# A change to a kernel

A Trainium2 kernel in Tile. Each change is traced through the code before it is run; then its result is given, and at the end why.

## The inputs

From the reference program:

~~~python
D_MODEL = 2048
BATCH = 1
SEQ = 256
DEPTH = 1
HEAD_DIM = 128
GDN_HEADS = 8
MOBA_HEADS = 8
GDN_WIDTH = GDN_HEADS * HEAD_DIM
MOBA_WIDTH = MOBA_HEADS * HEAD_DIM
MIX_WIDTH = GDN_WIDTH + MOBA_WIDTH
CONV_WIDTH = 4
GDN_CHUNK = 64
MOBA_BLOCK = 256
MOBA_TOPK = 3
MOBA_Q_CHUNK = 32
N_GROUPS = 4
EXPERTS_PER_GROUP = 8
N_EXPERTS = N_GROUPS * EXPERTS_PER_GROUP
TOPK_IN_GROUP = 2
D_EXPERT = 512
EXPERT_ROW_BLOCK = 128
RMS_EPS = 1e-6
NEG_INF = -1e30
IN_SPLITS = (GDN_WIDTH, GDN_WIDTH, GDN_WIDTH, GDN_WIDTH, GDN_HEADS, GDN_HEADS, MOBA_WIDTH, MOBA_WIDTH, MOBA_WIDTH)
IN_PROJ_WIDTH = 4 * GDN_WIDTH + 2 * GDN_HEADS + 3 * MOBA_WIDTH
kernel_name = 'hybrid_gdn_moba_hier_moe_block'
_drawn_inputs = setup_inputs
def setup_inputs(seed: int = 0) -> dict:
    key = jax.random.key(seed)
    ks = jax.random.split(key, 20)
    f32 = jnp.float32
    def nrm(k, shape, scale):
        return jax.random.normal(k, shape, f32) * scale
    x = nrm(ks[0], (BATCH, SEQ, D_MODEL), 1.0)
    norm_mix_w = 1.0 + nrm(ks[1], (DEPTH, D_MODEL), 0.02)
    w_in = nrm(ks[2], (DEPTH, D_MODEL, IN_PROJ_WIDTH), D_MODEL ** -0.5)
    gdn_conv_w = nrm(ks[3], (DEPTH, CONV_WIDTH, 3 * GDN_WIDTH), CONV_WIDTH ** -0.5)
    gdn_A_log = jnp.log(jax.random.uniform(ks[4], (DEPTH, GDN_HEADS), f32, 1.0, 16.0))
    dt = jnp.exp(jax.random.uniform(ks[5], (DEPTH, GDN_HEADS), f32, float(np.log(1e-3)), float(np.log(1e-1))))
    gdn_dt_bias = dt + jnp.log(-jnp.expm1(-dt))
    gdn_out_norm_w = 1.0 + nrm(ks[6], (DEPTH, HEAD_DIM), 0.02)
    moba_out_norm_w = 1.0 + nrm(ks[7], (DEPTH, HEAD_DIM), 0.02)
    w_out = nrm(ks[8], (DEPTH, MIX_WIDTH, D_MODEL), MIX_WIDTH ** -0.5)
    norm_ffn_w = 1.0 + nrm(ks[9], (DEPTH, D_MODEL), 0.02)
    w_router_group = nrm(ks[10], (DEPTH, D_MODEL, N_GROUPS), D_MODEL ** -0.5)
    b_router_group = nrm(ks[11], (DEPTH, N_GROUPS), 0.01)
    w_router_expert = nrm(ks[12], (DEPTH, D_MODEL, N_EXPERTS), D_MODEL ** -0.5)
    b_router_expert = nrm(ks[13], (DEPTH, N_EXPERTS), 0.01)
    w_expert_gate = nrm(ks[14], (DEPTH, N_EXPERTS, D_MODEL, D_EXPERT), D_MODEL ** -0.5)
    w_expert_up = nrm(ks[15], (DEPTH, N_EXPERTS, D_MODEL, D_EXPERT), D_MODEL ** -0.5)
    w_expert_down = nrm(ks[16], (DEPTH, N_EXPERTS, D_EXPERT, D_MODEL), D_EXPERT ** -0.5)
    norm_final_w = 1.0 + nrm(ks[17], (D_MODEL,), 0.02)
    return {'x': x, 'norm_mix_w': norm_mix_w, 'w_in': w_in, 'gdn_conv_w': gdn_conv_w,
            'gdn_A_log': gdn_A_log, 'gdn_dt_bias': gdn_dt_bias, 'gdn_out_norm_w': gdn_out_norm_w,
            'moba_out_norm_w': moba_out_norm_w, 'w_out': w_out, 'norm_ffn_w': norm_ffn_w,
            'w_router_group': w_router_group, 'b_router_group': b_router_group,
            'w_router_expert': w_router_expert, 'b_router_expert': b_router_expert,
            'w_expert_gate': w_expert_gate, 'w_expert_up': w_expert_up,
            'w_expert_down': w_expert_down, 'norm_final_w': norm_final_w}
def setup_inputs(seed=0):
    import zlib
    import numpy as np
    out = dict(_drawn_inputs(seed))
    spreads = {}
    factors = {'gdn_out_norm_w': 3.711,
     'b_router_group': 23.316,
     'norm_final_w': 7.977,
     'moba_out_norm_w': 3.942,
     'norm_ffn_w': 2.849,
     'b_router_expert': 8.0}
    for name, (base, spread) in spreads.items():
        noise = np.random.default_rng([zlib.crc32(name.encode()), seed]).standard_normal(out[name].shape)
        drawn = base * np.exp(spread * noise) if base else spread * noise
        out[name] = jnp.asarray(drawn.astype(out[name].dtype))
    for name, factor in factors.items():
        out[name] = (out[name] * factor).astype(out[name].dtype)
    return out
~~~

## The kernel

This version passes the check below. Parts that the changes do not touch are left out, as marked.

~~~python
import itertools
from contextlib import ExitStack
import concourse.bass as bass
import concourse.tile as tile
from concourse import mybir
from concourse._compat import with_exitstack
F32 = mybir.dt.float32
F32R = mybir.dt.float32r
BF = mybir.dt.bfloat16
I32 = mybir.dt.int32
AF = mybir.ActivationFunctionType
OP = mybir.AluOpType
AX = mybir.AxisListType
PSUM = bass.MemoryType.PSUM
DRAM = bass.MemoryType.DRAM
D = 2048
T = 256
HD = 128
NK = D // 128
NE = 32
EB, NATB = 8, 3
FE = 512
SL = 64
EPS = 1e-6
BIG = 1e30
NX, NA = 2, 5
FIRST = "x" * NX + "a" * NA + "mrm"
ROUND = "x" * NX + "a" * NA + "mm"
NQ = NE // 4
PFI, PF0 = 3, 1
XA, XB = 2, 4
WARM = (10, 2, 2)
HT, KQB, MKD = 4, 6, 0
LASTS = ((0, 0, 512), (1, 0, 512), (0, 512, 512), (1, 512, 512), (0, 1024, 512), (1, 1024, 512), (0, 1536, 512),
         (1, 1536, 256), (1, 1792, 256))
BS = 128 * 128 + 128
def bcast_rows(ap, offset, n, parts=128):
    return bass.AP(tensor=ap.tensor, offset=ap.offset + offset, ap=[[0, parts], [1, n]])
@with_exitstack
def tile_block(ctx, tc, x, norm_mix_w, w_in, conv_w, A_log, dt_bias, gonw, monw, w_out, nfw,
               w_rg, b_rg, w_re, b_re, w_g, w_u, w_d, nfinal, out, dbg=None):
    nc = tc.nc
    def dump(name, ap):
        if dbg is not None and name in dbg:
            nc.sync.dma_start(dbg[name], ap)
    pool = ctx.enter_context
    cst = pool(tc.tile_pool(name="cst", bufs=1))
    xp = pool(tc.tile_pool(name="xp", bufs=1))
    pp = pool(tc.tile_pool(name="pp", bufs=1, space=PSUM))
    drp = pool(tc.tile_pool(name="drp", bufs=1, space=DRAM))
    wxm = pool(tc.tile_pool(name="wxm", bufs=1, reuse_waits="tile"))
    rawp = pool(tc.tile_pool(name="rawp", bufs=1, reuse_waits="tile"))
    keep = pool(tc.tile_pool(name="keep", bufs=1, reuse_waits="tile"))
    lstk = ExitStack()
    late = lstk.enter_context(tc.tile_pool(name="late", bufs=1))
    ring = lstk.enter_context(tc.tile_pool(name="ring", bufs=1))
    xtp = pool(tc.tile_pool(name="xtp", bufs=1, side="right", reuse_waits="tile"))
    pre = ExitStack()
    prc = pre.enter_context(tc.tile_pool(name="prc", bufs=1, side="right"))
    order = ExitStack()
    order.enter_context(tc.manual_schedule())
    def ps_proj(name):
        return pp.tile([128, 512], F32, name=name, tag="pj", bufs=4)
    def ps_tmp(name):
        return pp.tile([128, 512], F32, name=name, tag="pt", bufs=4)
    xs = xp.tile([128, 2, D], F32, name="xs")
    xv = x.rearrange("o (b p) d -> (o p) b d", p=128)
    def load_x(c0, n):
        for b in range(2):
            nc.sync.dma_start(xs[:, b, c0:c0 + n], xv[:, b, c0:c0 + n])
    rn = xp.tile([16, 128], F32, name="rn")
    nc.sync.dma_start(rn, norm_mix_w.rearrange("o (c p) -> (o c) p", p=128))
    load_x(0, 512)
    di = prc.tile([128, 128], I32, name="di")
    nc.gpsimd.iota(di, pattern=[[1, 128]], base=0, channel_multiplier=-1)
    ident = cst.tile([128, 128], F32, name="ident")
    nc.vector.tensor_scalar(ident, di, 0.0, None, op0=OP.is_equal)
    mhalf = cst.tile([128, 16], F32, name="mhalf")
    nc.vector.memset(mhalf, -0.5)
    halves_ = prc.tile([128, 2, 8], F32, name="halves")
    nc.vector.memset(halves_[:, 0], 0.5)
    nc.vector.memset(halves_[:, 1], -0.5)
    ones1 = prc.tile([128, 1], F32, name="ones1")
# ... lines 84 to 86 left out
    nfe = cst.tile([128, 16], F32, name="nfe")
    colw = prc.tile([128, 114], F32, name="colw")
    nfr = prc.tile([128, 16], F32, name="nfr")
# ... lines 90 to 93 left out
    xt_ = [xtp.tile([128, 8, 2, T], F32R, name="xT", tag="xw", bufs=NX) for _ in range(2)]
    xh, xl = ([xt_[k // 8][:, k % 8, i] for k in range(NK)] for i in range(2))
    xhl = [xt_[k // 8][:, k % 8].rearrange("p a t -> p (a t)") for k in range(NK)]
    work = pre.enter_context(tc.tile_pool(name="work", bufs=1, side="right"))
    def wt(name, shape, tag=None, bufs=2, dt=F32):
        return work.tile(shape, dt, name=name, tag=tag or name, bufs=bufs)
# ... lines 100 to 107 left out
    aexp = prc.tile([128, 8], F32, name="aexp")
    dtb = prc.tile([128, 8], F32, name="dtb")
    wr = late.tile([128, NK, 36], F32, name="wr")
    brow = cst.tile([128, 36], F32, name="brow")
    tile_of = lambda k: slice(k // 8 * 1024 + k % 8, k // 8 * 1024 + k % 8 + 1017, 8)
    def later_loads():
        nc.sync.dma_start(aexp, bcast_rows(A_log, 0, 8))
        nc.sync.dma_start(dtb, bcast_rows(dt_bias, 0, 8))
        yield
        nc.sync.dma_start(wr[:, :, 0:4], w_rg.rearrange("o (k p) n -> (o p) k n", p=128))
        yield
        nc.sync.dma_start(wr[:, :, 4:36], w_re.rearrange("o (k p) n -> (o p) k n", p=128))
        yield
        nc.sync.dma_start(nfe.rearrange("p (h k) -> p h k", k=8), nfw.rearrange("o (h p k) -> (o p) h k", p=128, k=8))
        nc.sync.dma_start(brow[:, 0:4], bcast_rows(b_rg, 0, 4))
        nc.sync.dma_start(brow[:, 4:36], bcast_rows(b_re, 0, 32))
        yield
    ss = prc.tile([128, 2, 4], F32, name="ss")
    rr = prc.tile([128, 2], F32, name="rr")
    R = prc.tile([128, T], F32, name="R")
    def norm_steps():
        for q in range(4):
            for b in range(2):
                sq = wt("sq", [128, 512], "nat", NATB)
                xq = xs[:, b, q * 512:(q + 1) * 512]
                if (q + b) % 2 == 0:
                    nc.scalar.activation(sq, xq, AF.Square, accum_out=ss[:, b, q:q + 1])
                else:
                    nc.vector.scalar_tensor_tensor(sq, xq, 1.0, xq, op0=OP.mult, op1=OP.mult, accum_out=ss[:, b, q:q + 1])
                yield
# ... lines 138 to 150 left out
    def x_step(k):
        pt = ps_tmp("px")
        for b in range(2):
            nc.tensor.transpose(pt[:, b * 128:(b + 1) * 128], xs[:, b, k * 128:(k + 1) * 128], ident)
        nc.scalar.activation(xh[k], pt[:, 0:256], AF.Copy, scale=nmc(k))
        nc.vector.scalar_tensor_tensor(xl[k], pt[:, 0:256], nmc(k), xh[k].bitcast(F32),
                                       op0=OP.mult, op1=OP.subtract)
    GK, GQ, GV, GZ, MQ, MK, MV = 1024, 0, 2048, 3072, 4112, 5136, 6160
    chunks = [("gk", 0), ("gq", 0), ("gv", 0), ("gz", 0), ("mv", 0), ("gk", 1), ("gq", 1), ("gv", 1),
              ("mk", 0), ("mq", 0), ("mk", 1), ("gz", 1), ("mq", 1), ("mv", 1),
              ("wo", 0), ("wo", 1), ("wo", 2), ("wo", 3)]
    base = {"gk": GK, "gq": GQ, "gv": GV, "gz": GZ, "mk": MK, "mq": MQ, "mv": MV, "wo": 0}
    narrow = lambda n: 16 <= n < 16 * 14 and chunks[n // 16][0] in ("gk", "gq", "gv", "mk", "mq")
    raws, splits = {}, {}
    RAWB, SPB = 4, 6
    def load(n):
        kind, hf = chunks[n // 16]
        src = w_out if kind == "wo" else w_in
        c0, k0 = base[kind] + hf * 512, n % 16
        t = rawp.tile([128, 2, 512], F32, name="w_raw", tag="raw", bufs=RAWB)
        if n in (4, 6, 8):
# ... lines 172 to 178 left out
        v = src[0, k0 * 128:(k0 + 2) * 128, c0:c0 + 512].rearrange("(k p) c -> p k c", p=128)
        for i in (0, 1) if n == 0 else [slice(0, 2)]:
            nc.sync.dma_start(t[:, i], v[:, i])
        raws[n], raws[n + 1] = t[:, 0], t[:, 1]
    def split(n):
        hi = ring.tile([128, 512], F32R, name="w_hi", tag="hi", bufs=SPB)
        nc.scalar.copy(hi, raws[n])
        home, tag = ((keep, "ph"), (keep, "pl"), (ring, "lo"))[n % 3]
        lo = home.tile([128, 512], F32R, name="w_lo", tag=tag, bufs=SPB // 3)
        nc.vector.tensor_sub(lo, raws.pop(n), hi.bitcast(F32))
        splits[n] = (hi, lo)
    NT = 16 * len(chunks)
    ahead = [0, 0]
    def stream(n):
        while ahead[0] < min(NT, n + 2 * RAWB, 2 * n + 8):
            load(ahead[0])
            ahead[0] += 2
        while ahead[1] < min(NT, n + SPB - 1, 2 * n + 1):
            split(ahead[1])
            ahead[1] += 1
    def unit_T(pb, n):
        k = n % 16
        wh, wl = splits.pop(n)
        for c in range(4):
            o, cs = quarter(pb, c), slice(c * 128, (c + 1) * 128)
            nc.tensor.matmul(o, wh[:, cs], xh[k], start=(k == 0 and c % 2 == 0), stop=False, skip_group_check=True)
            nc.tensor.matmul(o, wh[:, cs], xl[k], start=False, stop=False, skip_group_check=True)
        for c in range(4):
            o, cs = quarter(pb, c), slice(c * 128, (c + 1) * 128)
            nc.tensor.matmul(o, wl[:, cs], xh[k], start=False, stop=(k == NK - 1), skip_group_check=True)
    def unit_W(pb, n):
        wh, wl = splits.pop(n)
        for w, x in ((wh, xhl), (wl, xh)):
            for i in range(2):
                k = n % 8 * 2 + i
                for c in range(2):
                    cs = slice(i * 256 + c * 128, i * 256 + (c + 1) * 128)
                    if w is wh:
                        nc.tensor.matmul(pb[c], wh[:, cs], xhl[k], start=(k == 0), stop=False, skip_group_check=True)
                    else:
                        nc.tensor.matmul(pb[c][:, 0:256], wl[:, cs], xh[k], start=False, stop=(k == NK - 1),
                                         skip_group_check=True)
    def unit_N(pb, n, ah, al):
        k = n % 16
        wh, wl = splits.pop(n)
        for b in range(2):
            bs = slice(b * 128, (b + 1) * 128)
            nc.tensor.matmul(pb[b], ah[:, bs], wh, start=(k == 0), stop=False)
            nc.tensor.matmul(pb[b], al[:, bs], wh, start=False, stop=False)
        for b in range(2):
            nc.tensor.matmul(pb[b], ah[:, b * 128:(b + 1) * 128], wl, start=False, stop=(k == NK - 1))
    tasks = []
    clock = [0]
    def push(gen, delay=0, tail=False):
        tasks.append([clock[0] + delay, gen, tail])
    def tick(budget=3):
        clock[0] += 1
        for t in list(tasks):
            if not budget:
                break
            if t[0] <= clock[0]:
                budget -= 1
                try:
                    t[0] = clock[0] + (next(t[1]) or GAP)
                except StopIteration:
                    tasks.remove(t)
    GAP = 2
    tri_ = wt("tri", [128, 2, 128], "E", EB)
    tri_le, tri_gt = tri_[:, 0], tri_[:, 1]
    stri_bf = cst.tile([128, 128], BF, name="stri_bf")
    ones_bf = cst.tile([128, 128], BF, name="ones_bf")
    NEGD = prc.tile([128, 384], F32, name="NEGD")
    iot = cst.tile([128, SL], F32, name="iot")
    dsc = cst.tile([128, 32], F32, name="dsc")
    idc = prc.tile([128, 8, 32], F32, name="idc")
    dY = drp.tile([1, 8 * BS], F32, name="dY")
    wbs = wt("wbs", [128, NK, 32], "E", EB, F32R)
    beta = prc.tile([128, 2, 8], F32, name="beta")
    negG = prc.tile([128, 2, 8], F32, name="negG")
    suf = prc.tile([128, 8], F32, name="suf")
    drow = drp.tile([2, 8, 2, 128], F32, name="drow")
    pba = ps_tmp("pba")
    fold = prc.tile([32, 16], F32, name="fold")
# ... lines 262 to 290 left out
    def ba_step(k):
        nc.tensor.matmul(pba[0:32, 0:256], wbs[:, k, :], xh[k], start=(k == 0), stop=False, skip_group_check=True)
        nc.tensor.matmul(pba[0:16, 0:256], wbs[:, k, 0:16], xl[k], start=False, stop=(k == NK - 1),
                         skip_group_check=True)
    def decay_task():
# ... lines 296 to 331 left out
        gg = prc.tile([128, 2, 8], F32, name="gg")
# ... lines 333 to 336 left out
        nc.tensor.matmul(pg[:, 0:16], tri_le, gg.rearrange("p b h -> p (b h)"), start=True, stop=True,
                         skip_group_check=True)
        nc.tensor.matmul(pg[:, 16:24], tri_gt, gg[:, 0], start=False, stop=True, skip_group_check=True)
        rows = prc.tile([128, 2, 8, 2], F32, name="rows")
        nc.vector.tensor_copy(rows[:, 1], pg[:, 0:16].rearrange("p (b h) -> p h b", b=2))
# ... lines 342 to 347 left out
        rsb = prc.tile([32, 128], F32, name="rsb")
        nc.scalar.copy(rsb, pr[:32, 0:128])
        yield
        nc.sync.dma_start(drow.rearrange("a h b t -> (a h b) t"), rsb)
        push(decay(0), 3)
    E, decayed = {}, set()
    def decay(hf):
# ... lines 355 to 377 left out
    def quarter(pb, h):
        return pb[h // 2][:, (h % 2) * 256:(h % 2) * 256 + 256]
    def conv_silu(q, c0, dst):
        cc = [wt("cc", [128, 2, T], "E", EB) for _ in range(2)]
        ss_, ts = [c[:, 0] for c in cc], [c[:, 1] for c in cc]
        for i in range(2):
            if len(q[i]) == 1:
                nc.vector.tensor_mul(ss_[i], q[i][0], R)
                nc.vector.scalar_tensor_tensor(ts[i], q[i][0], cw(3, c0 + i), R, op0=OP.mult, op1=OP.mult)
            else:
                nc.scalar.copy(ts[i], q[i][1])
        if len(q[0]) > 1:
            yield 1
            for i in range(2):
                nc.vector.tensor_add(ss_[i], q[i][0], ts[i])
                nc.vector.tensor_mul(ss_[i], ss_[i], R)
                nc.vector.tensor_scalar(ts[i], ss_[i], cw(3, c0 + i), None, op0=OP.mult)
        yield 2
        for tap in (2, 1, 0):
            s = 3 - tap
            for i in range(2):
                nc.vector.scalar_tensor_tensor(ts[i][:, s:T], ss_[i][:, 0:T - s], cw(tap, c0 + i), ts[i][:, s:T],
                                               op0=OP.mult, op1=OP.add)
        yield 2
        for i in range(2):
            nc.scalar.activation(dst(i), ts[i], AF.Silu)
        yield 1
    def pair_of(pb, sub):
        if len(pb) == 2 and sub is None:
            return [(b[:, 0:256], b[:, 256:512]) for b in pb]
        return [(quarter(pb, 2 * sub + i),) for i in range(2)]
    kq, bv, zs, pss, YY, scaled, summed = {}, {}, {}, {}, {}, set(), []
    rk2 = [prc.tile([128, 4, 2], F32, name=f"rk2{hf}") for hf in range(2)]
    bq = [prc.tile([128, 2, 4, 2], F32, name=f"bq{hf}") for hf in range(2)]
    def qk_task(hf, la, parts_):
        c0 = base["gk"] if la == 0 else base["gq"]
        for sub, q in parts_:
            def dst(i):
                if la == 0:
                    kq[4 * hf + 2 * sub + i] = wt("kq", [128, 2, T], "kq", KQB)
                return kq[4 * hf + 2 * sub + i][:, la]
            yield from conv_silu(q, c0 // 128 + 4 * hf + 2 * sub, dst)
            sqs = []
            for i in range(2):
                s2 = wt("s2", [128, T], "s2", 4)
                nc.scalar.activation(s2, kq[4 * hf + 2 * sub + i][:, la], AF.Square)
                sqs.append(s2)
            yield 2
            if la == 0 and sub == 0:
                pss[hf] = ps_tmp("pss")
            for i in range(2):
                for b in range(2):
                    c = ((2 * sub + i) * 2 + la) * 2 + b
                    nc.tensor.matmul(pss[hf][:, c:c + 1], sqs[i][:, b * 128:(b + 1) * 128], ones1,
                                     start=(la + sub + i + b == 0), stop=True, skip_group_check=True)
            summed.append((hf, la, sub))
        if sub == 0:
            return
        assert (hf, la, 0) in summed
        if la == 0:
            return
        rk = wt("rk", [128, 2, 4, 2], "rk", 1)
        psv = pss[hf][:, 0:16].rearrange("p (h a b) -> p a h b", h=4, a=2)
        nc.vector.tensor_scalar(rk[:, 0], psv[:, 0], EPS, None, op0=OP.add)
        nc.vector.tensor_scalar(rk[:, 1], psv[:, 1], EPS, float(HD), op0=OP.add, op1=OP.mult)
        nc.vector.reciprocal(rk2[hf], rk[:, 0])
        nc.gpsimd.tensor_tensor(bq[hf].rearrange("p a h b -> p a (h b)"), rk.rearrange("p a h b -> p a (h b)"), halves_,
                                op=OP.pow)
        yield 4
        nc.vector.tensor_mul(bq[hf][:, 0], bq[hf][:, 0], beta[:, :, 4 * hf:4 * hf + 4].rearrange("p b h -> p h b"))
        scaled.add(hf)
        yield 1
        for h in range(6):
            if h < 4:
                H = 4 * hf + h
                while H not in decayed:
                    yield 1
                e = E[H]
                p0 = ps_tmp("pA0")
                nc.tensor.matmul(p0, kq[H][:, 0, 0:128], kq[H].rearrange("p a t -> p (a t)"), start=True, stop=True)
                e0 = e[:, 0:4].rearrange("p s t -> p (s t)")
                nc.vector.scalar_tensor_tensor(e0, p0, rk2[hf][:, h, 0:1], e0, op0=OP.mult, op1=OP.mult)
                p1 = ps_tmp("pA1")
                p1v = p1[:, 0:256].rearrange("p (a t) -> p a t", a=2)
                nc.tensor.matmul(p1v, kq[H][:, 0, 128:256], kq[H][:, :, 128:256], start=True, stop=True)
                nc.vector.scalar_tensor_tensor(e[:, 4:6], p1v, rk2[hf][:, h, 1:2], e[:, 4:6], op0=OP.mult, op1=OP.mult)
            if h >= 2:
                nc.sync.dma_start(square(dU[hf], h - 2), E[4 * hf + h - 2][:, 0:5:4])
            yield 1
        yield 2
        side.append(inverse(hf))
    side = []
    def side_step():
        if side:
            try:
                next(side[0])
            except StopIteration:
                side.pop(0)
    def inverse(hf):
        UB = wt("UB", [128, 32, 32], "nat", NATB)
        for g in range(4):
            nc.sync.dma_start(UB[32 * g:32 * g + 32], blocks(dU[hf], 0, 32))
        YB = wt("YB", [128, 8, 32], "YB", 1)
        nc.vector.tensor_copy(YB, idc)
        for _ in range(6):
# ... lines 483 to 493 left out
        for g in range(4):
            nc.sync.dma_start(blocks(dY, 8 * 128 * g, 8), YB[32 * g:32 * g + 32])
        push(heads(hf), 3)
    def heads(hf):
        for h in range(4):
            y = wt("YY", [128, 2, 2, 128], "YY", 4)
            YY[4 * hf + h] = y
            nc.sync.dma_start(y[:, 1], square(dY, h))
            push(head_task(4 * hf + h), 5)
            yield 1
    dU = [drp.tile([1, 8 * BS], F32, name=f"dU{hf}") for hf in range(2)]
    def square(t, h):
        return bass.AP(tensor=t.tensor, offset=t.offset + 2 * h * BS, ap=[[128, 128], [BS, 2], [1, 128]])
    def blocks(t, off, rows):
        return bass.AP(tensor=t.tensor, offset=t.offset + off, ap=[[BS // 4, 32], [128, rows], [1, 32]])
    def v_task(hf, parts_):
        for sub, q in parts_:
            vs = {}
            def dst(i):
                vs[i] = wt("vT", [128, T], "s2", 4)
                return vs[i]
            yield from conv_silu(q, base["gv"] // 128 + 4 * hf + 2 * sub, dst)
            yield 1
            while hf not in scaled:
                yield 1
            for i in range(2):
                h = 2 * sub + i
                H = 4 * hf + h
                pv = ps_tmp("pv")
                bv[H] = wt("bv", [128, 2, 128], "bv", 5)
                for b in range(2):
                    nc.tensor.transpose(pv[:, b * 128:(b + 1) * 128], vs[i][:, b * 128:(b + 1) * 128], ident)
                for b in range(2):
                    nc.scalar.activation(bv[H][:, b], pv[:, b * 128:(b + 1) * 128], AF.Copy, scale=bq[hf][:, 0, h, b:b + 1])
                yield 1
    def z_evac(hf, pb):
        z = wt("zs", [128, 2, 512], "nat", NATB)
        for b in range(2):
            nc.scalar.activation(z[:, b], pb[b], AF.Silu, scale=rr[:, b:b + 1])
        for h in range(4):
            zs[4 * hf + h] = z[:, :, h * 128:(h + 1) * 128]
    def out_head(og, h, wcol):
        pt = ps_tmp("pto")
        for b in range(2):
            nc.tensor.transpose(pt[:, b * 128:(b + 1) * 128], og[:, b], ident)
        mh, ml = mx["h", h // 8][:, h % 8], mx["l", h // 8][:, h % 8]
        nc.scalar.activation(mh, pt[:, 0:256], AF.Copy, scale=wcol)
        nc.vector.scalar_tensor_tensor(ml, pt[:, 0:256], wcol, mh.bitcast(F32),
                                       op0=OP.mult, op1=OP.subtract)
    done = [0]
    def head_task(H):
        e, y = E[H], YY[H]
        L0, A0, L1, A1 = e[:, 0:2], e[:, 2:4], e[:, 4], e[:, 5]
        U = [L0[:, 0], L1]
        nc.vector.transpose(y[:, 0].rearrange("p b t -> p (b t)"), y[:, 1].rearrange("p b t -> p (b t)"))
        ZT = wt("ZT", [128, 2, 64], "ZT", 4)
        for n in (32, 64):
# ... lines 551 to 557 left out
            for i, (a, c) in enumerate(lows):
                if i:
                    nc.vector.tensor_copy(ZT[c, :, 0:n], pzv[c, :, 0:n])
                else:
                    nc.scalar.copy(ZT[c, :, 0:n], pzv[c, :, 0:n])
            yield
# ... lines 564 to 592 left out
        nc.tensor.matmul(po[:, 0:128], A0[:, 0], u[:, 0], start=True, stop=True, skip_group_check=True)
        nc.tensor.matmul(po[:, 128:256], A0[:, 1], u[:, 0], start=False, stop=False, skip_group_check=True)
        nc.tensor.matmul(po[:, 128:256], A1, u[:, 1], start=False, stop=True, skip_group_check=True)
        og = wt("og", [128, 2, 128], "og", 4)
        so = wt("so", [128, 2], "so", 6)
        rq = bq[H // 4][:, 1, H % 4]
        for b in range(2):
            nc.scalar.activation(og[:, b], po[:, b * 128:(b + 1) * 128], AF.Square, scale=rq[:, b:b + 1],
                                 accum_out=so[:, b:b + 1])
        yield 1
        nc.vector.tensor_scalar(so, so, 1.0 / HD, EPS, op0=OP.mult, op1=OP.add)
        nc.gpsimd.tensor_tensor(so, so, mhalf[:, 0:2], op=OP.pow)
        yield 1
        nc.vector.tensor_mul(so, so, rq)
        for b in range(2):
            nc.vector.scalar_tensor_tensor(og[:, b], po[:, b * 128:(b + 1) * 128], so[:, b:b + 1], zs[H][:, b],
                                           op0=OP.mult, op1=OP.mult)
        yield
        out_head(og, H, gocol)
        done[0] += 1
        if done[0] == 4:
            push(decay(1), 1)
    PT, rs, mvv = {}, {}, {}
    scale = HD ** -0.5
    def mkq_task(hf, la, parts_):
        for sub, q in parts_:
            for i in range(2):
                H = 8 + 4 * hf + 2 * sub + i
                if la == 0:
                    kq[H] = wt("mkq", [128, 2, T], "kq", KQB)
                m = kq[H][:, la]
                nc.scalar.copy(m, q[i][1])
            yield 1
            for i in range(2):
                m = kq[8 + 4 * hf + 2 * sub + i][:, la]
                nc.vector.tensor_add(m, q[i][0], m)
                nc.vector.tensor_mul(m, m, R)
            yield 1
        mk_done.append((hf, la, sub))
        if la and sub:
            assert all((hf, i, j) in mk_done for i in range(2) for j in range(2))
            push(att_task(hf), 1)
    mk_done = []
    def att_task(hf):
        halves = ((0, slice(0, 128)), (1, slice(128, 384)))
        mxs = {}
        for h in range(6):
            if h < 4:
                H = 4 * hf + h
                k_, q_ = kq[8 + H][:, 0], kq[8 + H][:, 1]
                ps = ps_tmp("psc")
                nc.tensor.matmul(ps[:, 0:128], q_[:, 0:128], k_[:, 0:128], start=True, stop=True, skip_group_check=True)
                nc.tensor.matmul(ps[:, 128:384], q_[:, 128:256], k_, start=False, stop=True, skip_group_check=True)
                PT[H] = wt("sP", [128, 2, 384], "E", EB)
                s = PT[H][:, 0]
                nc.vector.scalar_tensor_tensor(s, NEGD, -(2.0 ** -(H + 1)) / scale, ps[:, 0:384],
                                               op0=OP.mult, op1=OP.add)
                m = wt("mx", [128, 2], "so", 6)
                for b, sl in halves:
                    nc.vector.reduce_max(m[:, b:b + 1], s[:, sl], axis=AX.X)
                nc.vector.tensor_scalar(m, m, -scale, None, op0=OP.mult)
                mxs[h] = m
            if 1 <= h < 5:
                H = 4 * hf + h - 1
                s = PT[H][:, 0]
                rs[H] = wt("smx", [128, 2], "smx", 5)
                for b, sl in halves:
                    nc.scalar.activation(s[:, sl], s[:, sl], AF.Exp, bias=mxs[h - 1][:, b:b + 1], scale=scale,
                                         accum_out=rs[H][:, b:b + 1])
            if h >= 2:
                H = 4 * hf + h - 2
                pt = ps_tmp("ptp")
                for c in range(3):
                    nc.tensor.transpose(pt[:, c * 128:(c + 1) * 128], PT[H][:, 0, c * 128:(c + 1) * 128], ident)
                nc.scalar.copy(PT[H][:, 1], pt[:, 0:384])
# ... lines 668 to 670 left out
    def mix_done(hf):
        half[hf] += 1
        if half[hf] == 2:
            push(pv_task(hf, 2 - hf), 2 - hf)
    def mv_evac(hf, pb):
        mvv[hf] = wt("mv", [128, 2, 512], "nat", NATB)
        for b in range(2):
            nc.scalar.activation(mvv[hf][:, b], pb[b], AF.Copy, scale=rr[:, b:b + 1])
    def pv_task(hf, gap):
        pos, ogs, sos = {}, {}, {}
        for h in range(8):
            if h < 4:
                H = 4 * hf + h
                v_ = mvv[hf][:, :, h * 128:(h + 1) * 128]
                P = PT[H][:, 1]
                po = ps_tmp("pmo")
                nc.tensor.matmul(po[:, 0:128], P[:, 0:128], v_[:, 0], start=True, stop=True, skip_group_check=True)
                nc.tensor.matmul(po[:, 128:256], P[:, 128:256], v_[:, 0], start=False, stop=False,
                                 skip_group_check=True)
                nc.tensor.matmul(po[:, 128:256], P[:, 256:384], v_[:, 1], start=False, stop=True,
                                 skip_group_check=True)
                og = wt("mog", [128, 2, 128], "og", 4)
# ... lines 693 to 712 left out
    def keep_warm(n):
        pw = ps_tmp("pw")
        for _ in range(n):
            nc.tensor.matmul(pw[:, 0:128], ident, ident, start=True, stop=True)
# ... lines 717 to 719 left out
    def column_steps():
        pc = ps_tmp("pc")
        nc.tensor.transpose(pc[:, 0:98], r0[:98], ident[:98, :98])
        nc.tensor.transpose(pc[:, 128:144], r1, ident[:16, :16])
        nc.vector.tensor_copy(colw[:, 0:98], pc[:, 0:98])
        nc.vector.tensor_copy(nfr, pc[:, 128:144])
        yield
        nc.scalar.copy(wbs[:, :, 0:16], wba)
        nc.vector.tensor_sub(wbs[:, :, 16:32], wba, wbs[:, :, 0:16].bitcast(F32))
        yield
    while ahead[0] < 8:
        load(ahead[0])
        ahead[0] += 2
# ... lines 733 to 740 left out
    for n in range(16 * 14):
        kind, hf = chunks[n // 16]
        k = n % 16
        if k == 0 or k == 8 and narrow(n):
            pb = [ps_proj("pj0"), ps_proj("pj1")]
        if XB <= n + XA < NK:
# ... lines 747 to 750 left out
        stream(n)
        if kind in ("gz", "mv"):
            unit_N(pb, n, xh[k], xl[k])
        elif narrow(n):
            unit_W(pb, n)
        else:
            unit_T(pb, n)
        if n >= 2:
            next(columns, None)
        if 6 <= n < NK + 6:
            ba_step(n - 6)
        if n >= 6:
            next(more_loads, None)
        if n == 0:
            for i in range(2):
                t = wxm.tile([128, 2, NK // 2, T], F32R, name="mhl", tag="wm", bufs=2)
                mx["h", i], mx["l", i] = t[:, 0], t[:, 1]
        if n >= 6:
            next(consts, None)
        side_step()
        tick()
        if n == NK + 6:
            push(decay_task())
        if k == 15 or k == 7 and narrow(n):
            if kind in ("gz", "mv"):
                parts_ = None
            elif narrow(n):
                parts_ = [(k // 8, pair_of(pb, None))]
            else:
                parts_ = [(sub, pair_of(pb, sub)) for sub in range(2)]
            if kind in ("gk", "gq"):
                push(qk_task(hf, int(kind == "gq"), parts_))
            elif kind == "gv":
                push(v_task(hf, parts_))
            elif kind == "gz":
                z_evac(hf, pb)
            elif kind in ("mk", "mq"):
                push(mkq_task(hf, int(kind == "mq"), parts_), MKD if (kind, hf) == ("mk", 0) else 0)
            else:
                mv_evac(hf, pb)
                mix_done(hf)
    r2 = cst.tile([128, 2], F32, name="r2")
    s2p = cst.tile([128, 2, 4], F32, name="s2p")
    prt = ps_tmp("prt")
    prv = prt[:, 0:72].rearrange("p (b n) -> p b n", b=2)
    def transpose_x2(k, pt):
        for b in range(2):
            nc.tensor.transpose(pt[:, b * 128:(b + 1) * 128], xs[:, b, k * 128:(k + 1) * 128], ident)
        return pt
    def route(k, xt):
        for b in range(2):
            nc.tensor.matmul(prv[:, b], xt[:, b * 128:(b + 1) * 128], wr[:, k], start=(k == 0 and b == 0),
                             stop=(k == NK - 1), skip_group_check=True)
    def last_columns(pb):
        for c0 in (1536, 1792):
            for b in range(2):
                sl = slice(c0, c0 + 256)
                nc.vector.tensor_add(xs[:, b, sl], xs[:, b, sl], pb[b][:, c0 - 1536:c0 - 1280])
        xt = {k: ring.tile([128, 512], F32, name="xt4", tag="hi", bufs=SPB)[:, 0:256] for k in range(12, 16)}
        pt = {k: transpose_x2(k, (ps_proj if k % 2 else ps_tmp)("px2"))[:, 0:256] for k in range(12, 16)}
        sl = slice(1536, 2048)
        nc.scalar.activation(pb[0], xs[:, 0, sl], AF.Square, accum_out=s2p[:, 0, 3:4])
        for k in range(12, 16):
            if k % 2:
                nc.scalar.copy(xt[k], pt[k])
            else:
                nc.vector.tensor_copy(xt[k], pt[k])
            route(k, xt[k])
        nc.vector.scalar_tensor_tensor(pb[1], xs[:, 1, sl], 1.0, xs[:, 1, sl], op0=OP.mult, op1=OP.mult,
                                       accum_out=s2p[:, 1, 3:4])
    def residual(c, pb):
        n = 512
        for c0 in range(c * 512, (c + 1) * 512, n):
            for b in range(2):
                nc.vector.tensor_add(xs[:, b, c0:c0 + n], xs[:, b, c0:c0 + n], pb[b][:, c0 - c * 512:c0 - c * 512 + n])
        for b in range(2):
            nc.scalar.activation(pb[b], xs[:, b, c * 512:(c + 1) * 512], AF.Square, accum_out=s2p[:, b, c:c + 1])
    def router_task(c):
        xts = {}
        for k in range(4 * c, 4 * c + 6):
            if k < 4 * c + 4:
                pt = transpose_x2(k, ps_tmp("px2"))
                xts[k] = late.tile([128, T], F32, name="xt", bufs=3)
                if k % 2:
                    nc.scalar.copy(xts[k], pt[:, 0:256])
                else:
                    nc.vector.tensor_copy(xts[k], pt[:, 0:256])
            if k > 4 * c + 1:
                route(k - 2, xts[k - 2])
            yield 1
    def kind_from(n):
        return itertools.islice(itertools.chain(FIRST, itertools.cycle(ROUND)), n, None)
    wx, ready, used = {"x": []}, [], [0]
    def raw_tiles(n):
        return [rawp.tile([128, 2, 512], F32, name="acc", tag="raw", bufs=RAWB) for _ in range(n)]
    def next_kind():
        used[0] += 1
        return next(kind_from(used[0] - 1))
    def wslot(kind):
        if kind == "r":
            return raw_tiles(4)
        if kind == "x":
            if len(wx["x"]) < NX:
                ts = [xtp.tile([128, 4096], F32, name="wx", tag="xw", bufs=NX)]
            else:
                ts = wx["x"][-NX:][:1]
            wx["x"] += ts
        elif kind == "a":
            ts = [wx["a"].tile([128, 4096], F32, name="we", tag="we", bufs=NA)]
        else:
            ts = [wxm.tile([128, 4096], F32, name="wm", tag="wm", bufs=2)]
        return [t.rearrange("p (k c) -> p k c", c=512) for t in ts]
    def fetch(srcs):
        ks = [next_kind() for _ in srcs]
        yield ks[0]
        a, b = [wslot(k) for k in ks]
        steps = [(i / len(ts), j, t, src[:, i * 8 // len(ts):(i + 1) * 8 // len(ts)])
                 for j, (ts, src) in enumerate(zip((a, b), srcs)) for i, t in enumerate(ts)]
        for i, (_, j, t, v) in enumerate(sorted(steps, key=lambda s: s[:2])):
            if i:
                yield ks[j]
            nc.sync.dma_start(t, v)
        yield [[ts[i * len(ts) // 8][:, i % (8 // len(ts))] for i in range(8)] for ts in (a, b)]
    def quad_loads(g):
        es = range(4 * g, 4 * g + 4)
# ... lines 876 to 880 left out
        if g == NQ - 1:
            rooms = {}
            for pr, c0, n in LASTS:
# ... lines 884 to 888 left out
                for j, ts in enumerate(rooms[pr]):
                    vs = [t.rearrange("p k c -> p (k c)").rearrange("p (f c) -> p f c", c=1024)[:, :, c0 % 1024:c0 % 1024 + n]
                          for t in ts]
                    m = 4 // len(ts)
                    for i, v in enumerate(vs):
                        src = w_d[0, es[2 * pr + j], i * m * 128:(i + 1) * m * 128, c0:c0 + n]
                        nc.sync.dma_start(v, src.rearrange("(f p) c -> p f c", p=128))
                    out.append([vs[f // m][:, f % m] for f in range(4)])
                yield out
            return
        for es2 in (es[:2], es[2:]):
            for half in range(2):
                yield from fetch([w_d[0, e, half * 256:(half + 1) * 256, :]
                                  .rearrange("(p k) c -> p k c", k=2).rearrange("p k (i c) -> p (k i) c", c=512)
                                  for e in es2])
    gen = [0, quad_loads(0)]
    asked = [next(gen[1])]
    def load_step():
        if asked[0] is None:
            gen[0] += 1
            gen[1] = quad_loads(gen[0])
            next(gen[1])
        t = next(gen[1])
        while t is not None and not isinstance(t, str):
            ready.append(t)
            t = next(gen[1], None)
        asked[0] = t
    def weights():
        while not ready:
            load_step()
        return ready.pop(0)
    def pieces(name, shape):
        return [keep.tile(shape, F32R, name=name + c, tag="p" + c, bufs=SPB // 3) for c in "hl"]
    def parts(half, h, engine=nc.vector):
        src = xs[:, :, half * 1024:(half + 1) * 1024].rearrange("p b (i k) -> p b k i", k=8)[:, :, 2 * h:2 * h + 2]
        hi, lo = pieces("x", [128, 2, 2, 128])
        nc.scalar.copy(hi, src)
        engine.tensor_sub(lo, src, hi.bitcast(F32))
        return hi, lo
    due, first_parts = 0, []
    for n in range(16 * 14, NT):
# ... lines 930 to 933 left out
        unit_N(pb, n, mx["h", n % 16 // 8][:, n % 8], mx["l", n % 16 // 8][:, n % 8])
        tick(3)
        if n % 16 == 15:
            if c < 3:
                residual(c, pb)
                push(router_task(c), 2, True)
            else:
                while tasks:
                    tick(8)
                last_columns(pb)
        if "a" not in wx and all(t[2] for t in tasks):
            pre.close()
            wx["a"] = pool(tc.tile_pool(name="wxa", bufs=1, side="right", reuse_waits="tile"))
        else:
            may = {"x": n >= 16 * 14 + PF0, "a": "a" in wx, "m": n >= NT - 7, "r": False}
            if may[asked[0]] and n >= due:
                due = max(due, n - 4) + (PFI if asked[0] == "x" else 2 * PFI)
                load_step()
        if n in (NT - 5, NT - 2):
            first_parts.append(parts(0, len(first_parts)))
    dump("x2", xs)
    lstk.close()
    ep = pool(tc.tile_pool(name="ep", bufs=1, reuse_waits="tile"))
    st = lambda n, shape, dt=F32: ep.tile(shape, dt, name=n)
    def one_hots(g):
        oh = ep.tile([128, 2, 4, SL], F32R, name="oh", bufs=1)
        for b in range(2):
            nc.vector.tensor_tensor(oh[:, b], iot[:, None, :].to_broadcast([128, 4, SL]),
                                    slot[:, b, 4 * g:4 * g + 4, None].to_broadcast([128, 4, SL]), op=OP.is_equal)
        return oh
    def to_hidden(ph, k0):
        hT = ep.tile([128, 2, 4 * SL], F32, name="hT", bufs=HT)
        nc.vector.tensor_tensor(hT, ph.rearrange("p (k s) -> p k s", k=2),
                                nfe[:, k0:k0 + 2, None].to_broadcast([128, 2, 4 * SL]), op=OP.mult)
        return hT
    def gather(oh, half, h, xp=None):
        ph = ps_tmp("ph")
        hi, lo = xp or parts(half, h)
        for w in (hi, lo):
            for b in range(2):
                for i in range(2):
                    nc.tensor.matmul(ph[:, i * 256:(i + 1) * 256], w[:, b, i],
                                     oh[:, b].rearrange("p e s -> p (e s)"), start=(w is hi and i + b == 0),
                                     stop=(w is lo and b == 1), skip_group_check=True)
        return to_hidden(ph, 8 * half + 2 * h)
    def hidden(pgu, half, hT, h, pr, ws):
        for i in range(2):
            kk = 2 * h + i
            for j in range(2):
                c0 = (2 * pr + j) * SL
                nc.tensor.matmul(pgu[j * SL:(j + 1) * SL], hT[:, i, c0:c0 + SL], ws[j][kk],
                                 start=(half + kk == 0), stop=(half == 1 and kk == 7))
    def banks():
        return [[ps_proj("pgate"), ps_proj("pup")] for _ in range(2)]
    def first_part():
        oh, pgu = one_hots(0), banks()
        ws = weights()
        hTs = [gather(oh, 0, h, first_parts[h]) for h in range(2)]
        more = [parts(0, h) for h in range(2, 4)]
        for h in range(4):
            if h == 2:
                hTs += [gather(oh, 0, i, more[i - 2]) for i in range(2, 4)]
            hidden(pgu[0][0], 0, hTs[h], h, 0, ws)
        return oh, hTs, pgu
    while 2 * len(ready) < len(FIRST):
        load_step()
    nc.vector.reduce_sum(r2, s2p, axis=AX.X)
# ... lines 1001 to 1011 left out
    def first_max(src, shape, mx, oh, one):
        idx = dsc[:, 32 - shape[-1]:32]
        idx = (idx[:, None, :] if len(shape) == 3 else idx[:, None, None, :]).to_broadcast(shape)
        nc.vector.reduce_max(mx, src, axis=AX.X)
        yield
# ... lines 1017 to 1032 left out
    def count(i, o):
        M = Mi[i]
        nc.vector.tensor_mul(M.rearrange("p b (g e) -> p b g e", e=8), o, ogb)
        nc.tensor.matmul(pq[:, 0:32], stri_bf, M[:, 0], start=(i == 0), stop=(i == 1), skip_group_check=True)
        nc.tensor.matmul(pq[:, 32:64], ones_bf, M[:, 0], start=False, stop=False, skip_group_check=True)
        nc.tensor.matmul(pq[:, 32:64], stri_bf, M[:, 1], start=False, stop=(i == 1), skip_group_check=True)
        for b in range(2):
            nc.tensor.matmul(pn[:, 0:32], ones_bf, M[:, b], start=(i == 0 and b == 0), stop=(i == 1 and b == 1))
    second = first_max(em, E8, m2, o2, eone)
    next(second)
# ... lines 1043 to 1049 left out
    slot = st("slot", [128, 2, 32])
# ... lines 1051 to 1055 left out
    GM = GMr[:, :, 0:32]
# ... lines 1057 to 1083 left out
    GO = st("GO", [128, 2, 32])
# ... lines 1085 to 1089 left out
    def overflow(n, noh):
        room = [wslot(next_kind())[0][:, 0:4] for _ in range(2)]
        with tc.For_i(0, n, 1):
            nc.vector.tensor_copy(noh, noh)
            cur = ep.tile([128, 1], F32, name="ov_cur")
            nc.vector.reduce_max(cur, key, axis=AX.X)
            oh = ep.tile([128, 32], F32, name="ov_oh")
            nc.vector.tensor_scalar(oh, key, cur, None, op0=OP.is_equal)
            go = ep.tile([128, 2], F32, name="ov_go")
            gs = ep.tile([128, 2, 32], F32, name="ov_gs")
# ... lines 1100 to 1103 left out
            ei = ep.tile([1, 1], I32, name="ov_ei")
# ... lines 1105 to 1126 left out
            for b in range(2):
                hg = ep.tile([128, 512], F32, name="hg")
# ... lines 1129 to 1133 left out
                hgT.append(ep.tile([128, 4, 128], F32, name="hgT", bufs=2))
# ... lines 1135 to 1145 left out
    def acc(b, c0, n=512):
        return wx["acc"][2 * b + c0 // 1024][:, c0 // 512 % 2, c0 % 512:c0 % 512 + n]
    def quad(g, last):
# ... lines 1149 to 1151 left out
        for half in range(2):
            nxt = []
            for i in range(2):
                for pr in range(2):
# ... lines 1156 to 1158 left out
                    for h in range(4):
                        hidden(pgu[pr][i], half, hTs[h], h, pr, ws)
                        if i + pr == 2 and half == 0:
                            nxt.append(gather(oh, 1, h))
            hTs = nxt
            if half == 0:
                for pr in range(2):
# ... lines 1166 to 1172 left out
                    GT.append(ep.tile([128, 2, 128], F32R, name="GT", bufs=2))
                    nc.scalar.copy(GT[pr].rearrange("p b t -> p (b t)"), pgt[:, 0:256])
                    sl.append(ep.tile([128, 2], F32, name="sl", bufs=4))
# ... lines 1176 to 1181 left out
        for pr in range(2):
            hg = ep.tile([128, 512], F32, name="hg")
# ... lines 1184 to 1186 left out
            for f in range(4):
                f0 = f // 2 * 256 + f % 2
                nc.tensor.transpose(pht[:, f * 128:(f + 1) * 128],
                                    hg[:, f * 128:f * 128 + 128] if last else hg[:, f0:f0 + 255:2], ident)
            hgT.append(ep.tile([128, 4, 128], F32, name="hgT", bufs=2))
            nc.scalar.copy(hgT[pr].rearrange("p f s -> p (f s)"), pht)
        if not last and g < NQ - 2:
            noh = one_hots(g + 1)
            nhT = [gather(noh, 0, h) for h in range(4)]
        if g == 0:
            wx["acc"] = raw_tiles(4)
        def split_y(pr, n, py):
            yh, yl = (t[:, 0:n] for t in pieces("y", [128, 512]))
            nc.scalar.activation(yh, py[:, 0:n], AF.Copy, scale=sl[pr][:, 1:2])
            nc.vector.scalar_tensor_tensor(yl, py[:, 0:n], sl[pr][:, 1:2], yh.bitcast(F32), op0=OP.mult, op1=OP.subtract)
            return yh, yl
        def combine(pr, c0, n, ys, then=None):
            for b in range(2):
                pc = ps_tmp("pcm")
                for i, y in enumerate(ys):
                    m = GT[pr][:, b]
                    nc.tensor.matmul(pc[:, 0:n], m if len(ys) == 2 else m.bitcast(F32), y, start=(i == 0),
                                     stop=(i == len(ys) - 1))
                nc.vector.tensor_add(acc(b, c0, n), acc(b, c0, n) if g + pr else xs[:, b, c0:c0 + n], pc[:, 0:n])
                if then:
                    then(b, c0, n, pc)
        for pr in range(0 if last else 2):
            py = [ps_proj(f"py{c}") for c in range(4)]
            for f in range(4):
# ... lines 1216 to 1223 left out
        if not last:
            if g < NQ - 2:
                start.append((noh, nhT, None))
            return
        fnb = [ep.tile([128, 512], F32, name="fnb", tag="hT", bufs=HT) for _ in range(4)]
# ... lines 1229 to 1232 left out
        fixed.enter_context(tc.manual_schedule())
        parts_ = [(pr, c0 + o, min(n, 512), o) for pr, c0, n in LASTS for o in range(0, n, 512)]
        sums = [p for p in parts_ if p[0]]
        sf = cst.tile([128, 2, len(sums)], F32, name="sf")
        rf = cst.tile([128, 2], F32, name="rf")
        fn = lambda c0, n: fnb[c0 // 512][:, c0 % 512:c0 % 512 + n]
        late_cols = [p[1] for p in sums[-2:]]
        def norm_part(b, c0, n, pc):
            i = [p[1] for p in sums].index(c0)
            if b and c0 == late_cols[-1]:
                nc.vector.scalar_tensor_tensor(pc[:, 0:n], acc(b, c0, n), 1.0, acc(b, c0, n), op0=OP.mult, op1=OP.mult,
                                               accum_out=sf[:, b, i:i + 1])
            else:
                nc.scalar.activation(pc[:, 0:n], acc(b, c0, n), AF.Square, accum_out=sf[:, b, i:i + 1])
            if c0 not in late_cols:
                nc.vector.tensor_mul(acc(b, c0, n), acc(b, c0, n), fn(c0, n))
        held = None
        for pr, c0, n, o in parts_:
# ... lines 1251 to 1257 left out
            if c0 == late_cols[-1]:
                y = ep.tile([128, 512], F32, name="hg")[:, 0:n]
                nc.scalar.activation(y, py[:, 0:n], AF.Copy, scale=sl[pr][:, 1:2])
                ys = (y,)
            else:
                ys = split_y(pr, n, py)
            if held:
                combine(*held)
            held = (pr, c0, n, ys, norm_part if pr else None)
        combine(*held)
        pre_ = cst.tile([128, 2], F32, name="pre_")
        nc.vector.reduce_sum(pre_, sf[:, :, 0:len(sums) - 1], axis=AX.X)
        nc.vector.tensor_scalar(pre_, pre_, 1.0 / D, EPS, op0=OP.mult, op1=OP.add)
        ov_ = out.rearrange("o (b p) d -> (o p) b d", p=128)
        for b in range(2):
            nc.vector.scalar_tensor_tensor(rf[:, b:b + 1], sf[:, b, len(sums) - 1:], 1.0 / D, pre_[:, b:b + 1],
                                           op0=OP.mult, op1=OP.add)
            nc.gpsimd.tensor_tensor(rf[:, b:b + 1], rf[:, b:b + 1], mhalf[:, 0:1], op=OP.pow)
        for b in range(2):
            for q in range(4):
# ... lines 1278 to 1281 left out
                elif q == 1 or (q, b) == (2, 1):
                    nc.scalar.activation(a, a, AF.Copy, scale=rf[:, b:b + 1])
                    queue = nc.scalar
                else:
                    nc.vector.tensor_scalar(a, a, rf[:, b:b + 1], None, op0=OP.mult)
                queue.dma_start(ov_[:, b, q * 512:(q + 1) * 512], a)
        fixed.close()
    def last_quad(noh):
        start.append((noh, [gather(noh, 0, h) for h in range(4)], None))
        quad(NQ - 1, True)
# ... lines 1292 to 1304 left out
_INS = ['x', 'norm_mix_w', 'w_in', 'gdn_conv_w', 'gdn_A_log', 'gdn_dt_bias', 'gdn_out_norm_w', 'moba_out_norm_w',
        'w_out', 'norm_ffn_w', 'w_router_group', 'b_router_group', 'w_router_expert', 'b_router_expert',
        'w_expert_gate', 'w_expert_up', 'w_expert_down', 'norm_final_w']
_OUTS = [((1, 256, 2048), 'float32')]
def kernel(**inputs):
# ... lines 1310 to 1316 left out
    for name in _INS:
        a = _np.ascontiguousarray(inputs[name])
        arrays[f"in_{name}_dram"] = a
        args.append(nc.dram_tensor(f"in_{name}_dram", a.shape, _mybir.dt.from_np(a.dtype), kind="ExternalInput").ap())
    for i, (shape, dtype) in enumerate(_OUTS):
        dt = _mybir.dt.from_np(_np.dtype(dtype))
        args.append(nc.dram_tensor(f"out_{i}_dram", shape, dt, kind="ExternalOutput").ap())
# ... lines 1324 to 1329 left out
~~~

## The check

Each version is built for the chip and then run in the instruction-level simulator with its race detector on. The run must end, and the outputs must be finite and agree with the reference within bounds. A version can fail by a data race, a semaphore race, a deadlock, NaN or inf, wrong values, a read of memory that it has not written, or a refusal by the build. The simulator fills memory that was never written with NaN and refuses most reads of bytes that still belong to an earlier tile. Tile gives a tile its slot at its first write; tiles of one tag take their slots in the order in which the code first writes them, while other ready work may be reordered; a deadlock over slots is found when the kernel is built.

## Change 1, to the kernel above

~~~diff
--- before.py
+++ after.py
@@ -231,7 +231,7 @@
     clock = [0]
     def push(gen, delay=0, tail=False):
         tasks.append([clock[0] + delay, gen, tail])
-    def tick(budget=3):
+    def tick(budget=4):
         clock[0] += 1
         for t in list(tasks):
             if not budget:
@@ -406,6 +406,7 @@
         if len(pb) == 2 and sub is None:
             return [(b[:, 0:256], b[:, 256:512]) for b in pb]
         return [(quarter(pb, 2 * sub + i),) for i in range(2)]
+    held_kq = [0]
     kq, bv, zs, pss, YY, scaled, summed = {}, {}, {}, {}, {}, set(), []
     rk2 = [prc.tile([128, 4, 2], F32, name=f"rk2{hf}") for hf in range(2)]
     bq = [prc.tile([128, 2, 4, 2], F32, name=f"bq{hf}") for hf in range(2)]
@@ -414,6 +415,7 @@
         for sub, q in parts_:
             def dst(i):
                 if la == 0:
+                    held_kq[0] += 1
                     kq[4 * hf + 2 * sub + i] = wt("kq", [128, 2, T], "kq", KQB)
                 return kq[4 * hf + 2 * sub + i][:, la]
             yield from conv_silu(q, c0 // 128 + 4 * hf + 2 * sub, dst)
@@ -458,6 +460,7 @@
                 e0 = e[:, 0:4].rearrange("p s t -> p (s t)")
                 nc.vector.scalar_tensor_tensor(e0, p0, rk2[hf][:, h, 0:1], e0, op0=OP.mult, op1=OP.mult)
                 p1 = ps_tmp("pA1")
+                held_kq[0] -= 1
                 p1v = p1[:, 0:256].rearrange("p (a t) -> p a t", a=2)
                 nc.tensor.matmul(p1v, kq[H][:, 0, 128:256], kq[H][:, :, 128:256], start=True, stop=True)
                 nc.vector.scalar_tensor_tensor(e[:, 4:6], p1v, rk2[hf][:, h, 1:2], e[:, 4:6], op0=OP.mult, op1=OP.mult)
@@ -616,9 +619,12 @@
     scale = HD ** -0.5
     def mkq_task(hf, la, parts_):
         for sub, q in parts_:
+            while la == 0 and held_kq[0] > KQB - 2:
+                yield 1
             for i in range(2):
                 H = 8 + 4 * hf + 2 * sub + i
                 if la == 0:
+                    held_kq[0] += 1
                     kq[H] = wt("mkq", [128, 2, T], "kq", KQB)
                 m = kq[H][:, la]
                 nc.scalar.copy(m, q[i][1])
@@ -643,6 +649,7 @@
                 ps = ps_tmp("psc")
                 nc.tensor.matmul(ps[:, 0:128], q_[:, 0:128], k_[:, 0:128], start=True, stop=True, skip_group_check=True)
                 nc.tensor.matmul(ps[:, 128:384], q_[:, 128:256], k_, start=False, stop=True, skip_group_check=True)
+                held_kq[0] -= 1
                 PT[H] = wt("sP", [128, 2, 384], "E", EB)
                 s = PT[H][:, 0]
                 nc.vector.scalar_tensor_tensor(s, NEGD, -(2.0 ** -(H + 1)) / scale, ps[:, 0:384],
~~~

### Trace

1. The hunks in order.
 - `tick(budget=4)`: up to four due generators advance per tick, not three. This touches emission order for every `work` tag and for PSUM tags `pj` and `pt`.
 - `held_kq = [0]`: a Python list, no device memory.
 - `dst` in `qk_task`: +1 per `kq` tile when `la == 0`.
 - The `h` loop of `qk_task`: -1 after `pA1` is named.
 - `mkq_task`: a `while` yields when `la == 0` and the count exceeds `KQB - 2` = 4, then +1 per `mkq` tile.
 - `att_task`: -1 after the two score matmuls.
 No shape, operand, index or semaphore changes.

2. Does every name exist before use? `held_kq` is assigned in the enclosing function before any task is pushed, and it is mutated through `[0]`, so no closure rebinding arises. `KQB` is 6.

3. Does the count match the tiles? `gk0` adds 4 and the `h` loop for `hf=0` subtracts 4 (h = 0..3). `gk1` does the same. `mk0` adds 2 per `sub`, 4 in all, and `att_task(0)` subtracts 4; `mk1` and `att_task(1)` likewise. The final value is 0. Each `dst(i)` runs once per tile, from `nc.scalar.activation(dst(i), ts[i], AF.Silu)`.

4. Is a decrement early relative to the last reader? In `qk_task` it stands before the `p1v` matmul that reads `kq[H]`, but no yield lies between, so no other generator sees the lower count before that matmul is emitted. In `att_task` both readers precede it. Tile still inserts the slot wait on those readers, so the counter cannot create a race. Some of `head_task` is left out; its printed lines use `E`, `YY`, `zs` and `bq`, not `kq`.

5. Can the guard overrun six slots? It admits at a count of 4 or less and both increments follow without a yield, giving at most 6. `qk_task` has no guard. `gk1` completes its halves at n=87 and n=95, where, besides its own tiles, only heads 0..3 can be outstanding. Their release needs `gq0` (n=31) and `decayed`, whose setting is partly left out. The long gap favours release; the larger budget does not cut the service of older entries.

6. Can the guard hang? `mk0` sub 0 is pushed at n=135: with heads 4..7 held the count is 4, so it passes, giving 6. `mk0` sub 1 is pushed at n=143 and needs heads 4 and 5 released. It holds its two `pj` banks; with four, the pair at n=144 takes the other two and the pair at n=152 wants these back. The guard must therefore open within ticks 144..150, since the add that reads these banks comes one tick after the copy. Without the guard, tiles 10 and 11 of the tag would be written right away, and that needed the same two releases earlier in emission order. The guard waits only where an immediate write would have met a full tag.

7. Could `mq0` meet a missing `kq[10]`? Its sub 1 is pushed at n=159, after the tick-150 limit of step 6, so the `pj` limit binds first. `mk1` sub 0 (n=167) needs 6 and 7 released; sub 1 (n=175) needs two releases by `att_task(0)`, pushed soon after n=159 with its first `h` steps releasing one each. That task depends on `mq0`, not on `mk1`: no cycle.

8. Does budget 4 upset other tags? `tasks` is scanned oldest first, so the first three due entries still advance and the fourth is extra. `E` has 8 slots: four decay tiles plus two `cc` per conv in flight. Convs of one kind come eight steps apart and last about six ticks, giving roughly 4+2+2. Later four `sP` join `E[4..7]`, giving 8. Faster service shortens overlaps, though a newer allocator can now run beside three older holders.

9. PSUM `pt` has four banks. `pss[hf]` lives from `gk` to `gq`, and each `head_task` holds `po` over two `yield 1`. Heads are staggered by one tick and the older reads first, so about two or three `po` live together; with `pss` that is up to four. A fifth bank wanted by another task could deadlock under `manual_schedule`. The deciding lines of `head_task`, `inverse` and `pv_task` are left out, so this stays a possibility only.

10. Could values change? Each accumulation into `pss` opens with `start` at `la + sub + i + b == 0`, and `assert (hf, la, 0) in summed` guards order. Later loads and streams do not depend on the budget, and the `wo` loop calls `tick(3)` explicitly. The arithmetic per task is unchanged.

11. Weighing: no race or value fault is found. The riskiest access is the `mkq` write into a `kq` slot, closed by `while la == 0 and held_kq[0] > KQB - 2`. The residue is a slot deadlock in `pt` or `E` from the denser emission, which the printed lines do not establish. The forecast is a pass.

Verdict before the run: it passes the check (chance of passing: 66 in 100).

### Result

The version passed the check. It also gave the right result on a Trainium2 chip.

## Why change 1 passed

A near version deadlocked:

~~~text
DeadlockException: Deadlock detected!
Tile mkq_3123 (needed by I-3124, InstTensorCopy from kernel.py::624) is waiting for a slot of tag 'kq' of pool 'work' (bufs=6); all of that tag's slots are held by kq_2038, kq_2040, kq_2188, kq_2190, mkq_2987, mkq_2989.
Tile w_raw_3192 (needed by I-3193, InstDMACopy from kernel.py::176) is waiting for a slot of tag 'raw' of pool 'rawp' (bufs=4); all of that tag's slots are held by w_raw_3064, w_raw_3095, w_raw_3132, w_raw_3164.
If the tiles on a line above must be live at the same time, raise bufs= for their tag or give some of them another tag.
  line 1324, in kernel: with _tile.TileContext(nc) as tc:
~~~

From that version to this one:

~~~diff
--- before.py
+++ after.py
@@ -230,7 +230,7 @@
     tasks = []
     clock = [0]
-    def push(gen, delay=0, tail=False, first=False):
-        tasks.insert(0 if first else len(tasks), [clock[0] + delay, gen, tail])
-    def tick(budget=3):
+    def push(gen, delay=0, tail=False):
+        tasks.append([clock[0] + delay, gen, tail])
+    def tick(budget=4):
         clock[0] += 1
         for t in list(tasks):
@@ -407,4 +407,5 @@
             return [(b[:, 0:256], b[:, 256:512]) for b in pb]
         return [(quarter(pb, 2 * sub + i),) for i in range(2)]
+    held_kq = [0]
     kq, bv, zs, pss, YY, scaled, summed = {}, {}, {}, {}, {}, set(), []
     rk2 = [prc.tile([128, 4, 2], F32, name=f"rk2{hf}") for hf in range(2)]
@@ -415,4 +416,5 @@
             def dst(i):
                 if la == 0:
+                    held_kq[0] += 1
                     kq[4 * hf + 2 * sub + i] = wt("kq", [128, 2, T], "kq", KQB)
                 return kq[4 * hf + 2 * sub + i][:, la]
@@ -459,4 +461,5 @@
                 nc.vector.scalar_tensor_tensor(e0, p0, rk2[hf][:, h, 0:1], e0, op0=OP.mult, op1=OP.mult)
                 p1 = ps_tmp("pA1")
+                held_kq[0] -= 1
                 p1v = p1[:, 0:256].rearrange("p (a t) -> p a t", a=2)
                 nc.tensor.matmul(p1v, kq[H][:, 0, 128:256], kq[H][:, :, 128:256], start=True, stop=True)
@@ -617,7 +620,10 @@
     def mkq_task(hf, la, parts_):
         for sub, q in parts_:
+            while la == 0 and held_kq[0] > KQB - 2:
+                yield 1
             for i in range(2):
                 H = 8 + 4 * hf + 2 * sub + i
                 if la == 0:
+                    held_kq[0] += 1
                     kq[H] = wt("mkq", [128, 2, T], "kq", KQB)
                 m = kq[H][:, la]
@@ -644,4 +650,5 @@
                 nc.tensor.matmul(ps[:, 0:128], q_[:, 0:128], k_[:, 0:128], start=True, stop=True, skip_group_check=True)
                 nc.tensor.matmul(ps[:, 128:384], q_[:, 128:256], k_, start=False, stop=True, skip_group_check=True)
+                held_kq[0] -= 1
                 PT[H] = wt("sP", [128, 2, 384], "E", EB)
                 s = PT[H][:, 0]
@@ -780,11 +787,11 @@
                 parts_ = [(sub, pair_of(pb, sub)) for sub in range(2)]
             if kind in ("gk", "gq"):
-                push(qk_task(hf, int(kind == "gq"), parts_), first=True)
+                push(qk_task(hf, int(kind == "gq"), parts_))
             elif kind == "gv":
-                push(v_task(hf, parts_), first=True)
+                push(v_task(hf, parts_))
             elif kind == "gz":
                 z_evac(hf, pb)
             elif kind in ("mk", "mq"):
-                push(mkq_task(hf, int(kind == "mq"), parts_), MKD if (kind, hf) == ("mk", 0) else 0, first=True)
+                push(mkq_task(hf, int(kind == "mq"), parts_), MKD if (kind, hf) == ("mk", 0) else 0)
             else:
                 mv_evac(hf, pb)
~~~

The place most likely to break is tag `kq`, with `KQB` = 6. Chunk `gk` 1 holds four tiles and the first half of `mk` 0 two more, so the second half needs two of the four released. Their last reads are the `pA0` and `pA1` matmuls of `qk_task`. Under `tc.manual_schedule()` a `mkq` write emitted ahead of those matmuls waits for a slot that they must free.

The near version did this: its message lists four `kq` tiles and two `mkq` tiles as holders, with `mkq_3123` waiting. There `first=True` put new tasks at the head of `tasks`, and `mkq_task` wrote without asking. The `w_raw_3192` wait is likely a consequence.

Here `while la == 0 and held_kq[0] > KQB - 2` admits a pair at a count of at most 4, so at most 6 are held. Both decrements stand in the same unyielded stretch as the last reads. The new task also goes to the end of `tasks`, and each waiting `yield 1` spends one unit of budget, so `tick(budget=4)` leaves three for others. The order alone suffices: the kernel at the top has `tasks.append`, `tick(budget=3)` and no guard, so it differs from the near version only in `first=True`, and it passes. Whether the guard or the budget alone would repair the near version was not run. The deciding rule is in the code and the message: a pair can safely be written once its slots' last readers are emitted.

The trace in hindsight. The forecast was right. Steps 5 and 6 decided it: two increments without a yield from a count of 4 give 6, and the guard must open in ticks 144..150. Step 10 is false in "Later loads and streams do not depend on the budget": in the `wo` loop `all(t[2] for t in tasks)` decides when `pre.close()` runs and tag `we` opens, and the budget can change when those tasks end. The arithmetic is still unchanged. Steps 8 and 9 left slot counts of `E` and `pt` open, resting on left-out lines of `decay`, `head_task`, `inverse` and `pv_task`; the pass settles that neither deadlocks. It also settles the guard's window in step 6, which needed unseen lines of `decay`.

To carry over. When generators that share a tag are reordered under a manual schedule, count the held slots at each write and check that the last readers of the needed slots are emitted first. A guard that polls also needs its own share of the tick budget counted.
